# A change to a kernel

A Trainium2 kernel in raw Bass. Each change is traced through the code before it is run; then its result is given, and at the end why.

## The inputs

From the reference program:

~~~python
D_MODEL = 1024
BATCH = 1
SEQ = 1024
DEPTH = 1
DEC_BATCH = 1
DEC_SEQ = 64
PAST_LEN = 512
CHUNK = 64
HEAD_DIM = 64
A_HEADS = 8
A_KV = 2
IDX_HEADS = 4
IDX_DIM = 64
TOPK_MAX = 256
Q_BLOCK = 128
B_HEADS = 8
B_KV = 2
WINDOW = 128
W_CHUNKS = WINDOW // CHUNK
A_WIDTH = A_HEADS * HEAD_DIM
B_WIDTH = B_HEADS * HEAD_DIM
N_BUCKETS = 32
MAX_DISTANCE = 1024
EPS = 1e-6
NEG = -1e30
COL_NAMES = ('a_q', 'a_k', 'a_v', 'a_z', 'i_q', 'i_k', 'i_w', 'b_q', 'b_k', 'b_v', 'b_z', 'g_a', 'g_b')
COL_SIZES = (A_WIDTH, A_KV * HEAD_DIM, A_KV * HEAD_DIM, A_WIDTH, IDX_HEADS * IDX_DIM, IDX_DIM, IDX_HEADS,
             B_WIDTH, B_KV * HEAD_DIM, B_KV * HEAD_DIM, B_WIDTH, D_MODEL, D_MODEL)
IN_WIDTH = sum(COL_SIZES)
kernel_name = 'hybrid_dsa_swa_stream_step'
_drawn_inputs = setup_inputs
def setup_inputs(seed: int = 0) -> dict:
    key = jax.random.key(seed)
    ks = jax.random.split(key, 22)
    f32 = jnp.float32
    def nrm(k, shape, s=1.0):
        return s * jax.random.normal(k, shape, f32)
    wc = min(WINDOW, PAST_LEN)
    return {
        'x_prompt': nrm(ks[0], (BATCH, SEQ, D_MODEL)),
        'x_sample': nrm(ks[1], (DEC_BATCH, DEC_SEQ, D_MODEL)),
        'cache_a_k': nrm(ks[2], (DEPTH, DEC_BATCH, PAST_LEN, A_KV, HEAD_DIM)),
        'cache_a_v': nrm(ks[3], (DEPTH, DEC_BATCH, PAST_LEN, A_KV, HEAD_DIM)),
        'cache_a_ik': nrm(ks[4], (DEPTH, DEC_BATCH, PAST_LEN, IDX_DIM)),
        'cache_b_k': nrm(ks[5], (DEPTH, DEC_BATCH, wc, B_KV, HEAD_DIM)),
        'cache_b_v': nrm(ks[6], (DEPTH, DEC_BATCH, wc, B_KV, HEAD_DIM)),
        'c_prompt': nrm(ks[7], (BATCH, D_MODEL)),
        'c_sample': nrm(ks[8], (DEC_BATCH, D_MODEL)),
        'norm_g': 1.0 + nrm(ks[9], (DEPTH, D_MODEL), 0.05),
        'w_ada': nrm(ks[10], (DEPTH, D_MODEL, 3 * D_MODEL), 0.5 * D_MODEL ** -0.5),
        'b_ada': nrm(ks[11], (DEPTH, 3 * D_MODEL), 0.01),
        'w_in': nrm(ks[12], (DEPTH, D_MODEL, IN_WIDTH), D_MODEL ** -0.5),
        'a_q_norm': 1.0 + nrm(ks[13], (DEPTH, HEAD_DIM), 0.05),
        'a_k_norm': 1.0 + nrm(ks[14], (DEPTH, HEAD_DIM), 0.05),
        'b_q_norm': 1.0 + nrm(ks[15], (DEPTH, HEAD_DIM), 0.05),
        'b_k_norm': 1.0 + nrm(ks[16], (DEPTH, HEAD_DIM), 0.05),
        'b_sinks': nrm(ks[17], (DEPTH, B_HEADS)),
        'rel_bias': nrm(ks[18], (N_BUCKETS, A_HEADS + B_HEADS), 0.5),
        'w_oa': nrm(ks[19], (DEPTH, A_WIDTH, D_MODEL), A_WIDTH ** -0.5),
        'w_ob': nrm(ks[20], (DEPTH, B_WIDTH, D_MODEL), B_WIDTH ** -0.5),
        'w_out': nrm(ks[21], (DEPTH, D_MODEL, D_MODEL), D_MODEL ** -0.5),
    }
def setup_inputs(seed=0):
    import zlib
    import numpy as np
    out = dict(_drawn_inputs(seed))
    spreads = {}
    factors = {'cache_a_k': 5.068,
     'cache_a_v': 3.998,
     'cache_a_ik': 4.492,
     'b_ada': 4.099,
     'a_q_norm': 8.0,
     'b_q_norm': 43.38,
     'b_sinks': 64.0,
     'rel_bias': 6.302}
    for name, (base, spread) in spreads.items():
        noise = np.random.default_rng([zlib.crc32(name.encode()), seed]).standard_normal(out[name].shape)
        drawn = base * np.exp(spread * noise) if base else spread * noise
        out[name] = jnp.asarray(drawn.astype(out[name].dtype))
    for name, factor in factors.items():
        out[name] = (out[name] * factor).astype(out[name].dtype)
    return out
~~~

## The kernel

This version passes the check below. Parts that the changes do not touch are left out, as marked.

~~~python
import concourse.bass as bass
from concourse import mybir
from contextlib import ExitStack
F32 = mybir.dt.float32
F32R = mybir.dt.float32r
BF16 = mybir.dt.bfloat16
I32 = mybir.dt.int32
ALU = mybir.AluOpType
ACT = mybir.ActivationFunctionType
AX = mybir.AxisListType
D = 1024
KD = D // 128
SEQ, DEC, PAST, WIN = 1024, 64, 512, 128
TOK = SEQ + DEC
NT = SEQ // 128 + 1
SAMPLE = NT - 1
HD = 64
# ... lines 18 to 28 left out
def rows_of(t):
    return DEC if t == SAMPLE else 128
# ... lines 31 to 34 left out
def build_program(nc, t):
    ctx = ExitStack()
    with ctx:
        def at(name, shape, dt, offset):
            return nc.alloc_sbuf_tensor_at(name, shape, dt, offset=SBUF0 + offset)
        def sem(name):
            return ctx.enter_context(nc.semaphore(name))
        PS = ctx.enter_context(nc.psum_tensor("PS", [128, 8, 512], F32))
        def bank(b):
            return PS[:, b, :]
        HH = at("HH", [128, KD, TOK], F32R, 0)
        HL = at("HL", [128, KD, TOK], F32R, 34816)
        WB = 69632
# ... lines 48 to 50 left out
        XB = WB + 65536 + 8192
        XT = at("XT", [128, KD, TOK], F32, XB)
        IQT = at("IQT", [128, 4, TOK], F32R, XB)
        IKT = at("IKT", [128, 2, SEQ], F32R, XB + 17408)
        IKTS = at("IKTS", [128, 2, PAST + DEC], F32R, XB + 25600)
# ... lines 56 to 59 left out
        MASK = at("MASK", [128, 5184], BF16, XB + 24448)
# ... lines 61 to 84 left out
        IDF = small("IDF", [128, 128])
        IDR = small("IDR", [128, 128], F32R)
        IDB = small("IDB", [128, 128], BF16)
        GAM = small("GAM", [128, 4, HD])
        SINK = small("SINK", [128, 8])
        NSINK = small("NSINK", [128, 8])
# ... lines 91 to 106 left out
        NM = small("NM", [128, 2, 8])
        DEN = small("DEN", [128, 2, 8])
        ES = small("ES", [128, 2, 8])
        SD = small("SD", [128, 8])
        RDEN = small("RDEN", [128, 2, 8])
# ... lines 112 to 120 left out
        BTA = at("BTA", [128, 8, 1024], F32, 0)
        BTB = at("BTB", [128, 8, 256], F32, 32768)
        KTA = at("KTA", [128, 2, 2, SEQ], F32R, 40960)
        KTAS = at("KTAS", [128, 2, 2, PAST + DEC], F32R, 57344)
        QKV = at("QKV", [128, 2, NAT_W], F32, WB)
# ... lines 126 to 131 stand in the diff
        KTBS = at("KTBS", [128, 2, 2, WIN + DEC], F32R, 118784)
        VA = at("VA", [128, 8, 128], F32, 121856)
# ... lines 134 to 136 left out
        XNB = at("XNB", [128, 20, HD], F32, XB + 8192)
        XG = at("XG", [128, 20, HD], F32, XB + 13312)
# ... lines 139 to 141 left out
        RDT = at("RDT", [8, 2, 128], F32, 133632)
        PT = [at("PT0", [128, 1024], F32, SCB + 8192), at("PT1", [128, 1024], F32, SCB + 12288),
              at("PT2", [128, 1024], F32, XB + 18432)]
        KSC = at("KSC", [128, 2, 4, HD], F32R, SCB + 16384)
# ... lines 146 to 170 left out
        gz = nc.dram_tensor("gz", [3 * D, TOK], F32).ap()
        rdd = nc.dram_tensor("rdd", [2 * NT, 8, 128], F32).ap()
        attd = nc.dram_tensor("attd", [D, TOK], F32).ap()
        btad = nc.dram_tensor("btad", [128, 8, 1024], F32).ap()
        btbd = nc.dram_tensor("btbd", [128, 8, 256], F32).ap()
# ... lines 176 to 231 left out
        kva_in = sem("kva_in")
        kvb_in = sem("kvb_in")
# ... lines 234 to 240 stand in the diff
        xn4_ready = sem("xn4_ready")
        qs_hi = sem("qs_hi")
# ... lines 243 to 247 left out
        qk_pe = sem("qk_pe")
        min_done = sem("min_done")
# ... lines 250 to 252 left out
        tev_act = sem("tev_act")
        pv_pe = sem("pv_pe")
# ... lines 255 to 261 stand in the diff
        att_out = [sem(f"att_out{i}") for i in range(2)]
        z_in = [sem(f"z_in{i}") for i in range(3)]
        uq_in = [sem(f"uq_in{i}") for i in range(2)]
        az_hi = sem("az_hi")
        az_lo = sem("az_lo")
# ... lines 267 to 285 left out
        for tt in range(2, NT):
            SOFF[tt] = o
            o += keys_of(tt)
        MOFF = {}
        o = 0
        for tt in range(NT):
            MOFF[tt] = o
            o += keys_of(tt)
        PARTS = [(0, 128), (128, 512), (512, TOK)]
        SQ_ACT = (1, 3, 4, 5, 6, 7)
        HORDER = [(f, part) for f in range(2) for part in range(3)]
        W_HI = {4: 8, 5: 12}
        GK = KD + 1
        def tcols(tt):
            return slice(128 * tt, 128 * tt + rows_of(tt))
# ... lines 301 to 323 left out
        ITEMS = NT + PAST // 128
        EARLY_ROUNDS = 8
# ... lines 326 to 335 stand in the diff
            return keys_b(tt) if br else keys_of(tt)
        S0, S1 = -23, NU + 9
        TP = {s: [] for s in range(S0, S1)}
        for s in range(S0, S1):
            if 0 <= s - 2 < NU:
                for j in range((unit_keys(s - 2) + 511) // 512):
                    TP[s].append(("P", s - 2, j))
        for tt in range(NT):
# ... lines 344 to 350 left out
        for g in range(2 * NT):
            TP[GEND[g] + 2].append(("R", g, 0))
# ... lines 353 to 355 left out
        assert all(TQ[n][1] == ("Q", 0, n) for n in range(EARLY_T))
        PREP0 = {16 * (tt - 1): tt for tt in range(NT)}
# ... lines 358 to 364 stand in the diff
            return tt + 1 + (tt >= SAMPLE - 1) + (tt >= SAMPLE)
        EV = []
        for q, (_, x) in enumerate(TQ):
            if x[0] == "P" and unit_keys(x[1]) > 512:
# ... lines 369 to 373 left out
        def wait_evacs(eng, q):
            v, a = evacs(q)
            if v:
                eng.wait_ge(tev_dve, v)
            if a:
                eng.wait_ge(tev_act, a)
        def wait_evac(eng, q):
            eng.wait_ge(tev_dve if EV[q] == "V" else tev_act, evacs(q)[EV[q] == "S"])
        def last_t(u):
            return TIDX[("P", u, (unit_keys(u) + 511) // 512 - 1)]
        def t_evac(eng, copy, x, done):
            q = TIDX[x]
            eng.wait_ge(tr_pe, q + 1)
# ... lines 387 to 393 stand in the diff
                    eng.wait_ge(pv_pe, (u - 3) // 2 + 1)
                if full:
                    last = copy(dst[:, 0:full, 0:r], src[:, 0:full, 0:r])
                if part:
                    last = copy(dst[0:part, full, 0:r], src[0:part, full, 0:r])
            elif x[0] == "Q":
                if x[1] == 1:
                    eng.wait_ge(min_done, 8)
# ... lines 402 to 413 stand in the diff
                elif x[1] == SAMPLE:
                    dst = KTBS[:, :, :, WIN:WIN + DEC] if x[2] else KTAS[:, :, :, PAST:PAST + DEC]
                else:
                    dst = (KTB if x[2] else KTA)[:, :, :, tcols(x[1])]
                r = rows_of(x[1]) if x[0] == "K" else 128
                last = copy(dst, bank(4 + q % 2).rearrange("p (a b n) -> p a b n", a=2, b=2)[:, :, :, 0:r])
            last.then_inc(done, 1)
        def rsqrt_chain(link, out, ss, v, i, tmp, scale):
# ... lines 422 to 443 left out
        def _(sp):
# ... lines 445 to 467 left out
            def xn_load(tt):
                src = t["x_sample"] if tt == SAMPLE else t["x_prompt"][tcols(tt), :]
                sp.dma_start(XNAT[tt][0:rows_of(tt), :], src).then_inc(x_in[tt], 16)
# ... lines 471 to 510 left out
            for p, (c, j, w) in enumerate(PIECES):
# ... lines 512 to 537 left out
                if c == NCH - 1 and j == 0:
# ... lines 539 to 543 left out
                    for tt in range(2):
                        sp.dma_start(QKV[:, tt, :], snat[tcols(tt), :]).then_inc(qkv_in[tt], 16)
                    for dst, src in ((t["pa_v"], snat[0:SEQ, 640:768]), (t["sa_v"], snat[SEQ:TOK, 640:768]),
# ... lines 547 to 550 left out
                        sp.dma_start(dst, src).then_inc(copy_out, 16)
                if c == NCH - 1 and j == 9:
                    sp.wait_ge(bias_out, 16 * 5)
                    sp.wait_ge(lo_done, KD * NCH)
                    sp.dma_start(BT0[:], btad[:, :, 896:1024]).then_inc(kva_in, 16)
                    sp.wait_ge(mask_done, NT)
                    sp.dma_start(VA0[:], snat[0:128, 640:768]).then_inc(kva_in, 16)
                if c == NCH - 1 and j == 8:
                    sp.wait_ge(xn4_ready, 1)
                    sp.dma_start(t["pa_k"][tcols(0), :], XNB[:, 8:10, :]).then_inc(k_out, 16)
            sp.wait_ge(piece_pe, NP)
            vp = snat[0:SEQ, :].rearrange("(n p) c -> p n c", p=128)
            sp.dma_start(BTB[:], btbd).then_inc(kvb_in, 16)
            sp.dma_start(VB[:], vp[:, :, 1408:1536]).then_inc(kvb_in, 16)
            sp.dma_start(BTA[:, :, 768:1024], btad[:, :, 768:1024]).then_inc(kvc_in, 16)
            sp.dma_start(VA[:], vp[:, :, 640:768]).then_inc(kvc_in, 16)
            for dst, src in ((CK[:, 0:4, :], t["cache_ak"].rearrange("(n p) c -> p n c", p=128)), (CK[:, 4, :], t["cache_bk"]),
# ... lines 568 to 570 left out
                sp.dma_start(dst, src).then_inc(rest_in, 16)
# ... lines 572 to 582 left out
            def z_load(g):
                for i in range(2):
                    sp.wait_ge(att_out[i], 16 * min(3 * (g + 1), NT))
                g0, gn = GROUPS[g]
                sp.dma_start(ZST[g][:], att_v[:, :, g0:g0 + gn]).then_inc(z_in[g], 16)
            def g_load(i):
                j, g = OPROJ[i]
                g0, gn = GROUPS[g]
                for b in range(2):
                    sp.dma_start(GT[:, (i + 2) % 3, b, 0:gn], gz[D * (1 + b) + 128 * j:D * (1 + b) + 128 * (j + 1), g0:g0 + gn]).then_inc(g_in[i % 3], 16)
            def early_loads():
                sp.wait_ge(qs_lo, NT)
# ... lines 595 to 606 stand in the diff
                    g_load(0)
                if s == 13:
                    sp.dma_start(BTA[:, :, 0:768], btad[:, :, 0:768]).then_inc(bta_in, 16)
                tt = prep(s, LOAD_AT)
                if tt is not None and tt >= 2:
                    sp.wait_ge(xg_ready, tt - 1)
                    sp.dma_start(QKV[0:rows_of(tt), tt % 2, :], snat[tcols(tt), :]).then_inc(qkv_in[tt % 2], 16)
                if s in RD_AT:
                    g = RD_AT[s]
                    r = rows_of(g // 2)
# ... lines 617 to 637 stand in the diff
                    if tt >= 1:
                        sp.wait_ge(xn4_ready, tt + 1)
                        dst = t["sa_k"] if tt == SAMPLE else t["pa_k"][tcols(tt), :]
                        sp.dma_start(dst, XNB[0:r, 8:10, :]).then_inc(k_out, 16)
                    if tt == SAMPLE:
                        sp.dma_start(t["sb_k"][WIN - DEC:WIN, :], XNB[0:r, 18:20, :]).then_inc(k_out, 16)
                    if tt == SAMPLE - 1:
                        sp.dma_start(t["pb_k"], XNB[0:r, 18:20, :]).then_inc(k_out, 16)
                if s in OUT_AT:
                    g = OUT_AT[s]
                    tt, br = g // 2, g % 2
# ... lines 649 to 652 left out
            for i in range(3 * KD):
# ... lines 654 to 658 left out
                if i == 6:
                    sp.wait_ge(gated_out, 64)
                    for b in range(2):
                        sp.dma_start(GATE[:, b, :], bass.AP(gated.tensor, D * b, [[0, 128], [1, D]])).then_inc(gate_in, 16)
# ... lines 663 to 674 left out
            def x_load(i):
# ... lines 676 to 680 left out
                src = t["x_sample"] if tt == SAMPLE else t["x_prompt"][tcols(tt), :]
                sp.dma_start(XR[0:rows_of(tt), i % 3, :], src[:, YW * c:YW * (c + 1)]).then_inc(xr_in[i % 3], 16)
# ... lines 683 to 705 left out
        def _(pool):
# ... lines 707 to 738 left out
            for p, (c, j, w) in enumerate(PIECES):
                if c == 1:
                    continue
                if w[0] == "z":
# ... lines 743 to 747 left out
                    nc.gpsimd.tensor_tensor(STG[:, q % 3, 0:gn], ZS[:, z % 2, 0:gn], ZC[:, z % 2, 0:gn], ALU.mult).then_inc(z_pool, 1)
# ... lines 749 to 756 left out
            for s in range(S0, S1):
                tt = prep(s, NORM_AT)
                if tt is not None:
# ... lines 760 to 766 left out
                    last.then_inc(xg_ready, 1)
                    pool.wait_ge(xg_ready, tt + 1)
# ... lines 769 to 771 left out
                    nc.gpsimd.tensor_tensor(XNB[0:r, :, :], XG[0:r, :, :],
                                            RYQ[0:r, 20 * tt:20 * tt + 20].unsqueeze(2).broadcast_to([r, 20, HD]), ALU.mult).then_inc(xn4_ready, 1)
                tt = prep(s, SPLIT_AT)
                if tt is not None:
# ... lines 776 to 778 left out
                    for br in range(2):
# ... lines 780 to 782 left out
                        for d in range(2):
                            last = nc.gpsimd.tensor_tensor(KS[0:r, 2 * br:2 * br + 2, d, :], XG[0:r, 10 * br + 8:10 * br + 10, :],
                                                           ry[:, 8:10].unsqueeze(2).broadcast_to([r, 2, HD]), ALU.mult)
                    last.then_inc(qs_hi, 1)
                    pool.wait_ge(qs_hi, tt + 1)
                    for br in range(2):
                        nc.gpsimd.tensor_tensor(QS[0:r, 8 * br:8 * br + 8, 1, :], XNB[0:r, 10 * br:10 * br + 8, :],
                                                QS[0:r, 8 * br:8 * br + 8, 0, :].bitcast(F32), ALU.subtract)
                    for b in range(2):
                        for br in range(2):
# ... lines 793 to 799 stand in the diff
                    r = rows_of(g // 2)
                    pool.wait_ge(att_done, g + 1)
                    pool.wait_ge(rb_in, 32 * (g + 1))
                    z = ATS[:, g % 2, :, 0:r]
                    nc.gpsimd.tensor_tensor(z, z, RB[:, :, 0:r], ALU.mult).then_inc(zr_done, 1)
# ... lines 805 to 825 left out
            for i in range(NYC * NT):
# ... lines 827 to 834 left out
                nc.gpsimd.tensor_tensor(YO[0:r, i % 3, :], YT[0:r, i % 3, :], XR[0:r, i % 3, :], ALU.add).then_inc(y_add, 1)
        @block.scalar
        def _(act):
# ... lines 838 to 859 left out
            for q in range(2 * NT):
                tt, half = q // 2, q % 2
# ... lines 862 to 894 left out
            def relus(tt):
                for h in range(4):
                    n = SHEADS.index((tt, h))
                    r, nk = rows_of(tt), keys_of(tt)
# ... lines 899 to 915 left out
            for i in range(ITEMS + 1):
# ... lines 917 to 929 left out
                if i >= 1:
# ... lines 931 to 943 left out
                    nc.scalar.activation(dst, bank(3)[:, 0:256].rearrange("p (h n) -> p h n", h=2)[:, :, 0:r], ACT.Copy).then_inc(idx_tev, 1)
# ... lines 945 to 947 left out
            def bias_table(j):
# ... lines 949 to 953 left out
                nc.scalar.dma_start(dst[:, :, cols].rearrange("p h j -> h p j"),
                                    bass.AP(bvd.tensor, first, [[BIAS_L, 8], [-1, 128], [1, 256]])).then_inc(bias_out, 16)
            for p, (c, j, w) in enumerate(PIECES):
# ... lines 957 to 964 left out
                else:
                    gn = GROUPS[w[2]][1]
                    if w[0] == "g":
                        nc.scalar.activation(STG[:, q % 3, 0:gn], bank(pbank(p))[:, 0:gn], ACT.Sigmoid).then_inc(piece_ev, 1)
                    else:
# ... lines 970 to 973 left out
                        nc.scalar.activation(ZC[:, z % 2, 0:gn], bank(pbank(p))[:, 0:gn], ACT.Copy).then_inc(piece_ev, 1)
                        if z == GK:
                            act.wait_ge(wgate_pe, GK)
                            nc.scalar.activation(GSB[:], bank(6)[:, 0:D // 4], ACT.Copy).then_inc(gate_sb, 1)
                if j < KD:
                    w_hi(KD * (c + 1) + j)
                if c == 2 and j < 5:
# ... lines 981 to 987 stand in the diff
                nc.scalar.activation(ZH[:, ks, g0:g0 + gn], ZST[g][:, ks, :], ACT.Copy).then_inc(az_hi, 1)
            for s in range(S0, S1):
                if s == 0:
                    nc.scalar.activation(ES[:, 1, :], IDF[:, 0:8], ACT.Exp)
# ... lines 992 to 1022 stand in the diff
                        act.wait_ge(tr_pe, TIDX[("C", i - 1, 0)] + 1)
# ... lines 1024 to 1033 stand in the diff
                j, g = OPROJ[i]
                g0, gn = GROUPS[g]
# ... lines 1036 to 1043 stand in the diff
                    nc.scalar.activation(WOH[j % 2][:], ORAW[:, j % 2, :, :], ACT.Copy).then_inc(ow_hi, 1)
                if g == 1 and 2 <= j < 6:
# ... lines 1046 to 1053 left out
        def _(dve):
            V = nc.vector
            steps = [0]
            def link(ins):
                steps[0] += 1
                ins.then_inc(dve_step, 1)
                dve.wait_ge(dve_step, steps[0])
# ... lines 1061 to 1064 left out
            V.tensor_tensor(CSIL[:, :, 0:2], CS[:], CG[:], ALU.mult).then_inc(c_ready, 1)
            dve.wait_ge(ss_set, 1)
            for a, b in ((0, 4), (4, NT)):
# ... lines 1068 to 1076 left out
                for tt in range(a, b):
                    r = rows_of(tt)
                    V.tensor_scalar(XNAT[tt][0:r, :], XNAT[tt][0:r, :], RY[0:r, tt:tt + 1], None, ALU.mult).then_inc(xn_ready, 1)
# ... lines 1080 to 1082 left out
            V.tensor_copy(IDB[:], IDF[:]).then_inc(ident_ready, 1)
            V.tensor_scalar(NSINK[:], SINK[:], -1.0, None, ALU.mult)
            V.memset(SSQ[:], 1.0)
            for i in range(3):
                n = min(512, BIAS_L - 512 * i)
                dve.wait_ge(bias_pe, i + 1)
                V.tensor_scalar(BV[:, 512 * i:512 * i + n], bank((4, 5, 7)[i])[0:16, 0:n], -1.0, None, ALU.mult).then_inc(bias_sb, 1)
            def modulation(f):
                ks = slice(4 * f, 4 * f + 4)
                dve.wait_ge(ada_done, f + 1)
                V.tensor_copy(MROW[:, f, :], bank(2 + f)[:, 0:256]).then_inc(mrow_ready, 1)
# ... lines 1094 to 1104 left out
            def h_low(q, n):
                f, part = HORDER[q]
# ... lines 1107 to 1131 left out
            def scores(tt):
                r, nk = rows_of(tt), keys_of(tt)
# ... lines 1134 to 1144 left out
                if tt != SAMPLE:
                    dve.wait_ge(acc_done, SHEADS.index((tt, 3)) + 1)
# ... lines 1147 to 1165 left out
            def mask(tt):
                r, nk = rows_of(tt), keys_of(tt)
                V.tensor_scalar(MASK[0:r, MOFF[tt]:MOFF[tt] + nk], SC[0:r, SOFF[tt]:SOFF[tt] + nk],
                                -2.0e38, NEG_BIG, ALU.is_gt, ALU.mult).then_inc(mask_done, 1)
# ... lines 1170 to 1174 left out
            dve.wait_ge(acc_done, SHEADS.index((SAMPLE - 1, 3)) + 1)
# ... lines 1176 to 1178 left out
            for tt in range(2):
                nk = keys_of(tt)
                link(V.memset(MASK[:, MOFF[tt]:MOFF[tt] + nk], 0.0))
                V.memset(MASK[0:CHUNK, MOFF[tt] + nk - CHUNK:MOFF[tt] + nk], NEG_BIG).then_inc(mask_done, 1)
# ... lines 1183 to 1188 left out
            rsqrt_chain(link, RYQ[:], SSQ[:], RVQ[:], RIQ[:], RTQ[:], 1.0 / HD)
            ry = RYQ[:].rearrange("p (t h) -> p t h", h=10)[:, :, 0:8]
# ... lines 1191 to 1206 stand in the diff
                    for i in range(3):
                        dve.wait_ge(stg_out[i], 16 * NST[i])
# ... lines 1209 to 1265 stand in the diff
                j, g = OPROJ[i]
                gn = GROUPS[g][1]
# ... lines 1268 to 1271 left out
                V.tensor_tensor(TM[:, i % 2, 0, 0:gn], bank(2 * (i % 2))[:, 0:gn], GT[:, (i + 2) % 3, 0, 0:gn], ALU.mult)
                link(V.tensor_tensor(TM[:, i % 2, 1, 0:gn], bank(2 * (i % 2) + 1)[:, 0:gn], GT[:, (i + 2) % 3, 1, 0:gn], ALU.mult))
                V.tensor_tensor(TM[:, i % 2, 2, 0:gn], TM[:, i % 2, 0, 0:gn], TM[:, i % 2, 1, 0:gn], ALU.add).then_inc(m_dve, 1)
# ... lines 1275 to 1278 left out
            for i in range(NYC * NT):
# ... lines 1280 to 1284 left out
                V.tensor_tensor(YT[0:r, i % 3, :], bank(4 + i % 3)[0:r, 0:YW],
                                GATE[0:r, int(tt == SAMPLE), YW * c:YW * (c + 1)], ALU.mult).then_inc(y_mul, 1)
        @block.tensor
        def _(pe):
            T = nc.tensor
# ... lines 1290 to 1305 left out
            def project(i, f):
                r = rows_of(i)
                part = [q for q in range(3) if PARTS[q][1] >= 128 * i + r][0]
                pe.wait_ge(lo_done, 4 * (f + 1))
                pe.wait_ge(hl_done, 12 * f + 4 * part + 4)
# ... lines 1311 to 1361 left out
            def score_head(tt, h):
                r, nk = rows_of(tt), keys_of(tt)
                keys = IKTS if tt == SAMPLE else IKT
# ... lines 1365 to 1398 left out
            def score(tt, p):
                for h in range(4):
                    if h == 0:
                        if p is not None:
                            piece(p, [0])
                        pe.wait_ge(idx_tev, ITEMS if tt == SAMPLE else tt + 1)
# ... lines 1405 to 1435 left out
            score(SAMPLE, NT)
            def transposes(x):
                q = TIDX[x]
                if q >= 2:
                    wait_evac(pe, q - 2)
                out = bank(4 + q % 2)
# ... lines 1442 to 1456 stand in the diff
                        pe.wait_ge(cache_lo, x[1] + 1)
                        src = [KSC[:, kv, 2 * p:2 * p + 2, :] for kv in range(2) for p in range(2)]
                    else:
                        r = rows_of(x[1])
                        pe.wait_ge(qs_lo, x[1] + 1)
                        if x[0] == "Q":
                            src = [QS[0:r, 4 * x[2] + b, :, :] for b in range(4)]
                        else:
                            src = [KS[0:r, 2 * x[2] + kv, 2 * p:2 * p + 2, :] for kv in range(2) for p in range(2)]
# ... lines 1466 to 1476 left out
            for s in range(S0, S1):
# ... lines 1478 to 1483 left out
                if s == 32:
                    pe.wait_ge(rest_in, 96)
# ... lines 1486 to 1492 stand in the diff
                        pe.wait_ge(min_done, u - 1)
                    if br == 0:
# ... lines 1495 to 1508 stand in the diff
                        transposes(x)
# ... lines 1510 to 1516 stand in the diff
                        pe.wait_ge(att_done, g - 1)
                    kb = (nk + 127) // 128
                    for b in range(kb):
                        m = min(128, nk - 128 * b)
                        for kv in range(2):
                            half = slice(HD * kv, HD * (kv + 1))
                            if br == 0:
                                v = VAS[0:m, b, half] if tt == SAMPLE else VA[0:m, b, half] if tt else VA0[:, half]
                            else:
                                v = VBS[0:m, b, half] if tt == SAMPLE else VB[0:m, max(tt - 1, 0) + b, half]
                            last = T.matmul(PS[half, 6 + br, 128 * h:128 * h + r], v, PT[(u + kv) % 3][0:m, 128 * b:128 * b + r],
                                            start=(b == 0), stop=(b == kb - 1))
                    last.then_inc(pv_pe, 1)
            for i in range(3 * KD):
                j, g = OPROJ[i]
# ... lines 1532 to 1542 stand in the diff
                last.then_inc(o_pe, 1)
            for i in range(NYC * NT):
# ... lines 1545 to 1606 left out
~~~

## The check

Each version is built for the chip and then run in the instruction-level simulator with its race detector on. The run must end, and the outputs must be finite and agree with the reference within bounds. A version can fail by a data race, a semaphore race, a deadlock, NaN or inf, wrong values, a read of memory that it has not written, or a refusal by the build. The simulator fills memory that was never written with NaN and refuses most reads of bytes that still belong to an earlier tile. The race detector takes semaphore waits and drains, with what follows from them, as order. Queue order serves between TensorE's matmuls and transposes, except in the row-tile case below; on another engine it does not order a compute instruction's write after an earlier compute instruction's read, whatever the distance. It also counts as data races, when nothing orders them, two engines on one PSUM bank and 32-partition quadrant, reads included; two matmuls from different row tiles of one tiling mode into one bank and quadrant; and two Pool instructions in which different Q7 cores both read or both write the same 16 partitions, the cores being counted from each operand's start partition. A wait on an engine's compute instruction covers its earlier compute instructions. Most reads of SBUF or PSUM bytes last written under another tensor's name are refused, padding included.

## Change 1, to the kernel above

~~~diff
--- before.py
+++ after.py
@@ -126,6 +126,12 @@
         QS = at("QS", [128, 16, 2, HD], F32R, WB + 12288)
         KS = at("KS", [128, 4, 4, HD], F32R, WB + 20480)
         QT = [at("QT0", [128, 16, 128], F32R, WB + 24576), at("QT1", [128, 16, 128], F32R, WB + 65536)]
+        QTP = at("QTP", [128, 16, DEC], F32R, WB + 24576)
+        BTAP = at("BTAP", [128, 4, PAST + DEC], F32, 23552)
+        BTBP = at("BTBP", [128, 4, WIN + DEC], F32, 121856)
+        IDP = at("IDP", [DEC, 2, DEC], BF16, 66560)
+        SINKP = at("SINKP", [128, 4], F32, 66816)
+        NSINKP = at("NSINKP", [128, 4], F32, 66848)
         BT0 = at("BT0", [128, 8, 128], F32, WB + 65536)
         VA0 = at("VA0", [128, 128], F32, SCB + 18432)
         KTB = at("KTB", [128, 2, 2, SEQ], F32R, 102400)
@@ -234,7 +240,8 @@
         kvc_in = sem("kvc_in")
         rest_in = sem("rest_in")
         bta_in = sem("bta_in")
-        zt_in = [sem(f"zt_in{i}") for i in range(2)]
+        btp_in = sem("btp_in")
+        zt_in = sem("zt_in")
         qkv_in = [sem(f"qkv_in{i}") for i in range(2)]
         rms_ready = sem("rms_ready")
         xg_ready = sem("xg_ready")
@@ -255,7 +262,7 @@
         sink_sum = sem("sink_sum")
         sink_act = sem("sink_act")
         rden_done = sem("rden_done")
-        rdd_out = [sem(f"rdd_out{i}") for i in range(2)]
+        rdd_out = sem("rdd_out")
         rb_in = sem("rb_in")
         zr_done = sem("zr_done")
         att_done = sem("att_done")
@@ -326,10 +333,14 @@
         SCORED = [tt for tt in range(2, NT)]
         SHEADS = [(tt, h) for tt in SCORED for h in range(4)]
         HEADS = [4 * (i % 2) + i // 2 for i in range(8)]
-        UNITS = [(0, br, h) for br in range(2) for h in HEADS]
-        UNITS += [(tt, br, HEADS[2 * i + n]) for tt in range(1, NT) for i in range(4) for br in range(2) for n in range(2)]
+        SPAIRS = [0, 2, 1, 3]
+        UNITS = [(tt, br, h) for tt in range(NT) for br in range(2) for h in (SPAIRS if tt == SAMPLE else HEADS)]
+        NU = len(UNITS)
+        U8 = 16 * SAMPLE
         GEND = [max(u for u, x in enumerate(UNITS) if x[:2] == (g // 2, g % 2)) + 1 for g in range(2 * NT)]
-        NU = len(UNITS)
+        AZ = [(0, 0), (1, 0), (0, 1), (1, 1), (2, 0), (2, 1)]
+        def nh(tt):
+            return 4 if tt == SAMPLE else 8
         OPROJ = [(0, 0), (0, 1), (1, 0), (1, 1), (0, 2), (1, 2)] + [(j, g) for j in range(2, KD) for g in range(3)]
         def unit_keys(u):
             tt, br, _ = UNITS[u]
@@ -358,7 +369,8 @@
         CACHE_STEP = {16 * (2 + i): i for i in range(5)}
         LOAD_AT, NORM_AT, SPLIT_AT = -7, -5, 2
         RD_AT, RB_AT, FIN_AT = ({GEND[g] + d: g for g in range(2 * NT)} for d in (1, 3, 4))
-        ZR_AT, OUT_AT = ({GEND[g] + (d if g < 2 * NT - 1 else e): g for g in range(2 * NT)} for d, e in ((7, 6), (8, 7)))
+        ZR_AT, OUT_AT = ({GEND[g] + (d if g < 2 * NT - 1 else e): g for g in range(2 * NT)} for d, e in ((7, 5), (8, 6)))
+        SINK_AT = {GEND[2 * tt + 1]: tt for tt in range(NT)}
         def prep(s, after):
             return PREP0.get(s - after)
         def k_stores(tt):
@@ -387,7 +399,7 @@
             src = bank(4 + q % 2).rearrange("p (b n) -> p b n", b=4)
             if x[0] == "P":
                 u, j = x[1], x[2]
-                r, nk = rows_of(UNITS[u][0]), unit_keys(u) - 512 * j
+                r, nk = 128, unit_keys(u) - 512 * j
                 full, part = min(4, nk // 128), nk % 128 if nk < 512 else 0
                 dst = PT[u % 3][:, 512 * j:512 * (j + 1)].rearrange("p (b n) -> p b n", b=4)
                 if u >= 3:
@@ -402,12 +414,12 @@
                 if x[1] >= 2:
                     eng.wait_ge(qk_pe, 16 * (x[1] - 1))
                 r = rows_of(x[1])
-                last = copy(QT[x[1] % 2][:, 4 * x[2]:4 * x[2] + 4, 0:r], src[:, :, 0:r])
+                last = copy(QTP[:, 4 * x[2]:4 * x[2] + 4, :] if x[1] == SAMPLE else QT[x[1] % 2][:, 4 * x[2]:4 * x[2] + 4, :], src[:, :, 0:r])
             elif x[0] == "R":
-                g, r = x[1], rows_of(x[1] // 2)
+                g, n = x[1], nh(x[1] // 2)
                 if g >= 2:
-                    eng.wait_ge(rdd_out[g % 2], 16 * (g // 2))
-                last = copy(RDT[:, g % 2, 0:r], src[0:8, 0, 0:r])
+                    eng.wait_ge(rdd_out, 16 * (g - 1))
+                last = copy(RDT[0:n, g % 2, :], src[0:n, 0, :])
             else:
                 if x[0] == "C":
                     dst = KTAS[:, :, :, 128 * x[1]:128 * (x[1] + 1)] if x[1] < 4 else KTBS[:, :, :, 0:WIN]
@@ -595,12 +607,23 @@
                 sp.wait_ge(tr_pe, TIDX[("K", SAMPLE, 1)] + 1)
                 sp.wait_ge(k_out, 16 * k_stores(SAMPLE))
                 sp.wait_ge(xn4_ready, NT)
-                z_load(0)
                 z_load(1)
                 for j in range(2):
                     o_load(j)
             for s in range(S0, S1):
-                if s == NU - 14:
+                if s == U8 - 8:
+                    sp.wait_ge(min_done, U8 - 8)
+                    for i in range(2):
+                        sp.dma_start(BTAP[DEC * i:DEC * (i + 1), :, :], btad.rearrange("p (a b) j -> p a b j", b=2)[0:DEC, :, i, 384:384 + PAST + DEC]
+                                     ).then_inc(btp_in, 16)
+                    sp.wait_ge(xg_ready, NT)
+                    z_load(0)
+                if s == U8 - 4:
+                    sp.wait_ge(pv_pe, (U8 - 8) // 2)
+                    for i in range(2):
+                        sp.dma_start(BTBP[DEC * i:DEC * (i + 1), :, :], btbd.rearrange("p (a b) j -> p a b j", b=2)[0:DEC, :, i, 0:WIN + DEC]
+                                     ).then_inc(btp_in, 16)
+                if s == U8:
                     early_loads()
                 if s == NU + 1:
                     sp.wait_ge(exp_done, NU)
@@ -617,21 +640,21 @@
                     if g >= 2:
                         sp.wait_ge(att_out[g % 2], 16 * (g // 2))
                     sp.dma_start(ATS[:, g % 2, :, 0:r],
-                                 gz[512 * (g % 2):512 * (g % 2) + 512, tcols(g // 2)].rearrange("(b p) n -> p b n", p=128)).then_inc(zt_in[g % 2], 16)
+                                 gz[512 * (g % 2):512 * (g % 2) + 512, tcols(g // 2)].rearrange("(b p) n -> p b n", p=128)).then_inc(zt_in, 16)
                 if s in RB_AT:
                     g = RB_AT[s]
-                    r = rows_of(g // 2)
+                    n = nh(g // 2)
                     wait_evac(sp, TIDX[("R", g, 0)])
-                    sp.dma_start(rdd[g, :, 0:r], RDT[:, g % 2, 0:r]).then_inc(rdd_out[g % 2], 16)
+                    sp.dma_start(rdd[g, 0:n, :], RDT[0:n, g % 2, :]).then_inc(rdd_out, 16)
                 if s - 1 in RB_AT:
                     g = RB_AT[s - 1]
                     r = rows_of(g // 2)
-                    sp.wait_ge(rdd_out[g % 2], 16 * (g // 2 + 1))
+                    sp.wait_ge(rdd_out, 16 * (g + 1))
                     if g >= 1:
                         sp.wait_ge(zr_done, g)
                     for kv in range(2):
                         sp.dma_start(RB[HD * kv:HD * (kv + 1), :, 0:r],
-                                     bass.AP(rdd.tensor, 1024 * g + 512 * kv, [[0, HD], [128, 4], [1, r]])).then_inc(rb_in, 16)
+                                     bass.AP(rdd.tensor, 1024 * g + 4 * r * kv, [[0, HD], [r, 4], [1, r]])).then_inc(rb_in, 16)
                 tt = prep(s, SPLIT_AT)
                 if tt is not None:
                     r = rows_of(tt)
@@ -793,7 +816,7 @@
                             last = nc.gpsimd.tensor_tensor(KS[0:r, 2 * br:2 * br + 2, 2 + b, :], XNB[0:r, 10 * br + 8:10 * br + 10, :],
                                                            KS[0:r, 2 * br:2 * br + 2, 0, :].bitcast(F32), ALU.subtract)
                     last.then_inc(qs_lo, 1)
-                if s == NU + 2:
+                if s == NU - 1:
                     wo_low(0)
                 if s in ZR_AT:
                     g = ZR_AT[s]
@@ -981,7 +1004,8 @@
                     bias_table(j)
                 if c == NCH - 1 and j == 9:
                     t_evac(act, nc.scalar.copy, TQ[1][1], tev_act)
-            def attention_high(g, half):
+            def attention_high(q):
+                g, half = AZ[q]
                 g0, gn = GROUPS[g]
                 act.wait_ge(z_in[g], 16)
                 ks = slice(4 * half, 4 * half + 4)
@@ -992,31 +1016,37 @@
                     act.wait_ge(mask_done, NT)
                 if s == 32:
                     act.wait_ge(rest_in, 96)
+                if s == NU:
+                    act.wait_ge(sink_sum, NT)
+                    nc.scalar.activation(ES[:, 0, 0:4], SD[:, 0:4], ACT.Exp).then_inc(sink_act, 1)
                 for x in TP[s]:
                     if EV[TIDX[x]] == "S" and TIDX[x] != 1:
                         t_evac(act, nc.scalar.copy, x, tev_act)
                 if 0 <= s < NU:
                     u = s
                     tt, br, h = UNITS[u]
-                    r, nk = rows_of(tt), unit_keys(u)
+                    r, nk = 128, unit_keys(u)
                     act.wait_ge(min_done, u + 1)
-                    if h == 0 and tt >= 1:
-                        act.wait_ge(rden_done, 2 * tt + br - 1)
                     if u >= 3:
                         act.wait_ge(tr_pe, last_t(u - 3) + 1)
                     nc.scalar.activation(PB[u % 3][0:r, 0:nk], LG[u % 2][0:r, 0:nk], ACT.Exp, scale=-1.0,
                                          bias=NM[0:r, br, h:h + 1], accum_out=DEN[0:r, br, h:h + 1]).then_inc(exp_done, 1)
-                if s == NU - 3:
+                if s == U8:
+                    act.wait_ge(min_done, U8 - 8)
+                    attention_high(0)
+                if s == U8 + 4:
+                    attention_high(1)
+                if s == U8 + 5:
                     act.wait_ge(oraw_in[0], 16)
-                    act.wait_ge(qk_pe, NU - 16)
+                    act.wait_ge(qk_pe, U8)
                     nc.scalar.activation(WOH[0][:], ORAW[:, 0, :, :], ACT.Copy).then_inc(ow_hi, 1)
-                if s in (NU - 1, NU + 1):
-                    act.wait_ge(min_done, NU - 8)
-                    attention_high(0, int(s == NU + 1))
-                if s % 16 == 0 and 16 <= s <= NU:
-                    g = s // 16 - 1
-                    act.wait_ge(sink_sum, g + 1)
-                    nc.scalar.activation(ES[0:rows_of(g), 0, :], SD[0:rows_of(g), :], ACT.Exp).then_inc(sink_act, 1)
+                if s in SINK_AT and s < NU:
+                    tt = SINK_AT[s]
+                    act.wait_ge(sink_sum, tt + 1)
+                    nc.scalar.activation(ES[:, 0, :], SD[:], ACT.Exp).then_inc(sink_act, 1)
+                if s == NU + 1:
+                    act.wait_ge(min_done, NU)
+                    attention_high(2)
                 if s in CACHE_STEP:
                     i = CACHE_STEP[s]
                     if i >= 1:
@@ -1024,10 +1054,8 @@
                     for d in range(2):
                         last = nc.scalar.activation(KSC[:, :, d, :], CK[:, i, :].rearrange("p (h d) -> p h d", h=2), ACT.Copy)
                     last.then_inc(cache_hi, 1)
-            act.wait_ge(min_done, NU)
             act.wait_ge(pv_pe, NU // 2)
-            for half in range(2):
-                attention_high(1, half)
+            attention_high(3)
             act.wait_ge(oraw_in[1], 16)
             nc.scalar.activation(WOH[1][:], ORAW[:, 1, :, :], ACT.Copy).then_inc(ow_hi, 1)
             for i in range(3 * KD):
@@ -1036,8 +1064,8 @@
                 act.wait_ge(m_dve, i + 1)
                 nc.scalar.activation(MH[:, j, g0:g0 + gn], TM[:, i % 2, 2, 0:gn], ACT.Copy).then_inc(m_hi, 1)
                 if i == 1:
-                    for half in range(2):
-                        attention_high(2, half)
+                    for q in range(4, 6):
+                        attention_high(q)
                 if g == 2 and j + 2 < KD:
                     act.wait_ge(oraw_in[j % 2], 16 * (j // 2 + 2))
                     act.wait_ge(o_pe, i + 1)
@@ -1191,16 +1219,12 @@
             V.tensor_scalar(ry, ry, -HD ** -0.5, None, ALU.mult).then_inc(rms_ready, 1)
             pick_rounds((SAMPLE,), KSEL_S // 8, 3)
             def attention_low(q):
-                g, ks = q // 2, slice(4 * (q % 2), 4 * (q % 2) + 4)
+                g, half = AZ[q]
+                ks = slice(4 * half, 4 * half + 4)
                 g0, gn = GROUPS[g]
                 dve.wait_ge(az_hi, q + 1)
                 V.tensor_tensor(ZL[:, ks, g0:g0 + gn], ZST[g][:, ks, :], ZH[:, ks, g0:g0 + gn].bitcast(F32), ALU.subtract).then_inc(az_lo, 1)
             for s in range(S0, S1):
-                if s == NU + 2:
-                    dve.wait_ge(qk_pe, NU)
-                    attention_low(0)
-                if s == NU + 4:
-                    attention_low(1)
                 if s == 0:
                     dve.wait_ge(gated_out, 64)
                     dve.wait_ge(kva_in, 32)
@@ -1209,57 +1233,73 @@
                     dve.wait_ge(mask_done, NT)
                 if s == 6:
                     dve.wait_ge(kvb_in, 32)
+                    for i in range(2):
+                        V.tensor_copy(IDP[:, i, :], IDF[0:DEC, 0:DEC])
+                        half = slice(DEC * i, DEC * (i + 1))
+                        V.tensor_copy(SINKP[half, :], SINK[half, :].rearrange("p (a b) -> p a b", b=2)[:, :, i])
+                        V.tensor_scalar(NSINKP[half, :], SINK[half, :].rearrange("p (a b) -> p a b", b=2)[:, :, i], -1.0, None, ALU.mult)
                     V.memset(BTB[0:CHUNK, :, 192:256], NEG_BIG)
                     link(V.memset(BTB[CHUNK:128, :, 0:64], NEG_BIG))
                 if s == 16:
                     dve.wait_ge(kvc_in, 32)
                 if s == 32:
                     dve.wait_ge(bta_in, 16)
+                if s == U8:
+                    dve.wait_ge(btp_in, 64)
                 if 0 <= s < NU:
                     u = s
                     tt, br, h = UNITS[u]
-                    r, nk = rows_of(tt), unit_keys(u)
+                    r, nk = 128, unit_keys(u)
                     if br == 0:
-                        j0 = 384 if tt == SAMPLE else 896 - 128 * tt
-                        bias, init = BTA[0:r, h, j0:j0 + nk] if tt else BT0[:, h, :], 3.0e38
+                        j0 = 896 - 128 * tt
+                        bias = BTAP[:, h, :] if tt == SAMPLE else BTA[:, h, j0:j0 + nk] if tt else BT0[:, h, :]
+                        init = 3.0e38
                     else:
                         j0 = 128 if tt == 0 else 0
-                        bias, init = BTB[0:r, h, j0:j0 + nk], NSINK[0:r, h:h + 1]
+                        bias = BTBP[:, h, :] if tt == SAMPLE else BTB[:, h, j0:j0 + nk]
+                        init = (NSINKP if tt == SAMPLE else NSINK)[:, h:h + 1]
                     dve.wait_ge(qk_pe, u + 1)
                     if u >= 2:
                         dve.wait_ge(exp_done, u - 1)
                     v = PS[0:r, 2 * (u % 2):2 * (u % 2) + 2, :].rearrange("p b n -> p (b n)")[:, 0:nk]
                     V.tensor_tensor_reduce(out=LG[u % 2][0:r, 0:nk], in0=v, in1=bias, scale=1.0, scalar=init,
                                            op0=ALU.add, op1=ALU.min, accum_out=NM[0:r, br, h:h + 1]).then_inc(min_done, 1)
-                if s % 16 == 0 and 16 <= s <= NU:
-                    g = s // 16 - 1
-                    r = rows_of(g)
-                    dve.wait_ge(min_done, 16 * (g + 1))
-                    if g >= 1:
-                        dve.wait_ge(sink_act, g)
-                    V.tensor_tensor(SD[0:r, :], NM[0:r, 1, :], SINK[0:r, :], ALU.add).then_inc(sink_sum, 1)
+                if s in SINK_AT:
+                    tt = SINK_AT[s]
+                    n = nh(tt)
+                    dve.wait_ge(min_done, GEND[2 * tt + 1])
+                    if tt >= 1:
+                        dve.wait_ge(sink_act, tt)
+                    V.tensor_tensor(SD[:, 0:n], NM[:, 1, 0:n], (SINKP if tt == SAMPLE else SINK)[:], ALU.add).then_inc(sink_sum, 1)
                 for x in TP[s]:
                     if EV[TIDX[x]] == "V":
                         t_evac(dve, V.tensor_copy, x, tev_dve)
                 if s in RD_AT:
                     g = RD_AT[s]
                     tt, br = g // 2, g % 2
-                    r = rows_of(tt)
+                    n = nh(tt)
                     dve.wait_ge(exp_done, GEND[g])
                     if br:
                         dve.wait_ge(sink_act, tt + 1)
-                        link(V.tensor_tensor(DEN[0:r, 1, :], DEN[0:r, 1, :], ES[0:r, 0, :], ALU.add))
+                        link(V.tensor_tensor(DEN[:, 1, 0:n], DEN[:, 1, 0:n], ES[:, 0, 0:n], ALU.add))
                     if g >= 2:
                         dve.wait_ge(tr_pe, TIDX[("R", g - 2, 0)] + 1)
-                    V.reciprocal(RDEN[0:r, br, :], DEN[0:r, br, :]).then_inc(rden_done, 1)
+                    V.reciprocal(RDEN[:, br, 0:n], DEN[:, br, 0:n]).then_inc(rden_done, 1)
                 if s in FIN_AT:
                     g = FIN_AT[s]
                     r = rows_of(g // 2)
                     dve.wait_ge(pv_pe, GEND[g] // 2)
-                    dve.wait_ge(zt_in[g % 2], 16 * (g // 2 + 1))
+                    dve.wait_ge(zt_in, 16 * (g + 1))
                     z = ATS[:, g % 2, :, 0:r]
-                    V.tensor_tensor(z, bank(6 + g % 2).rearrange("p (b n) -> p b n", b=4)[:, :, 0:r], z, ALU.mult).then_inc(att_done, 1)
-            attention_low(2)
+                    V.tensor_tensor(z, bank(6 + g % 2)[:, 0:4 * r].rearrange("p (b n) -> p b n", b=4), z, ALU.mult).then_inc(att_done, 1)
+                if s == U8 + 2:
+                    dve.wait_ge(qk_pe, U8 - 8)
+                    attention_low(0)
+                if s == U8 + 6:
+                    attention_low(1)
+                if s == NU + 2:
+                    dve.wait_ge(qk_pe, NU)
+                    attention_low(2)
             dve.wait_ge(zr_done, 2 * NT)
             attention_low(3)
             for i in range(3 * KD):
@@ -1442,15 +1482,15 @@
                 if x[0] == "P":
                     u = x[1]
                     tt = UNITS[u][0]
-                    r, nk = rows_of(tt), unit_keys(u)
+                    r, nk = 128, unit_keys(u)
                     pe.wait_ge(exp_done, u + 1)
                     for b in range(4 * x[2], min(4 * x[2] + 4, (nk + 127) // 128)):
                         m = min(128, nk - 128 * b)
                         last = T.transpose(out[0:m, 128 * (b % 4):128 * (b % 4) + r], PB[u % 3][0:r, 128 * b:128 * b + m], IDF[0:r, 0:r])
                 elif x[0] == "R":
-                    g, r = x[1], rows_of(x[1] // 2)
+                    g, n = x[1], nh(x[1] // 2)
                     pe.wait_ge(rden_done, g + 1)
-                    last = T.transpose(out[0:8, 0:r], RDEN[0:r, g % 2, :], IDF[0:r, 0:r])
+                    last = T.transpose(out[0:n, 0:128], RDEN[:, g % 2, 0:n], IDF[:])
                 else:
                     if x[0] == "C":
                         r = 128
@@ -1486,7 +1526,7 @@
                 if 0 <= s < NU:
                     u = s
                     tt, br, h = UNITS[u]
-                    r, nk = rows_of(tt), unit_keys(u)
+                    nk = unit_keys(u)
                     if h == 0:
                         wait_evacs(pe, TIDX[("K", tt, 1)])
                     if u >= 2:
@@ -1495,14 +1535,18 @@
                         keys, k0 = (KTAS if tt == SAMPLE else KTA), 0
                     else:
                         keys, k0 = (KTBS, 0) if tt == SAMPLE else (KTB, 128 * max(tt - 1, 0))
+                    q = QTP[:, 8 * br + 2 * h:8 * br + 2 * h + 2, :].rearrange("p a n -> p (a n)") if tt == SAMPLE else QT[tt % 2][:, 8 * br + h, :]
+                    ident = IDP[:].rearrange("p a n -> p (a n)") if tt == SAMPLE else IDB[:]
+                    kv = h // 2 if tt == SAMPLE else h // 4
                     for b in range(0, nk, 512):
                         m = min(512, nk - b)
-                        out = PS[0:r, 2 * (u % 2) + b // 512, 0:m]
+                        out = PS[:, 2 * (u % 2) + b // 512, 0:m]
                         for part in range(2):
-                            last = T.matmul(out, QT[tt % 2][:, 8 * br + h, 0:r], keys[:, h // 4, part, k0 + b:k0 + b + m],
+                            last = T.matmul(out, q, keys[:, kv, part, k0 + b:k0 + b + m],
                                             start=(part == 0), stop=(part == 1 and br == 1))
                         if br == 0:
-                            last = T.matmul(out, IDB[0:r, 0:r], MASK[0:r, MOFF[tt] + b:MOFF[tt] + b + m], start=False, stop=True)
+                            r = rows_of(tt)
+                            last = T.matmul(out, ident, MASK[0:r, MOFF[tt] + b:MOFF[tt] + b + m], start=False, stop=True)
                     last.then_inc(qk_pe, 1)
                 for x in TP[s]:
                     if TIDX[x] >= EARLY_T:
@@ -1510,7 +1554,7 @@
                 if 0 <= s - 3 < NU and s % 2 == 0:
                     u = s - 4
                     tt, br, h = UNITS[u]
-                    r, nk = rows_of(tt), unit_keys(u)
+                    r, nk = 128, unit_keys(u)
                     wait_evacs(pe, last_t(u + 1))
                     g = 2 * tt + br
                     if h == 0 and g >= 2:
@@ -1532,11 +1576,13 @@
                 g0, gn = GROUPS[g]
                 if g == 0:
                     pe.wait_ge(ow_lo, j + 1)
-                if j == 0:
-                    pe.wait_ge(az_lo, 2 * (g + 1))
+                if i < 2:
+                    pe.wait_ge(min_done, NU)
                 if i >= 2:
                     pe.wait_ge(m_dve, i - 1)
                 for b in range(2):
+                    if j == 0:
+                        pe.wait_ge(az_lo, AZ.index((g, b)) + 1)
                     for k in range(4 * b, 4 * b + 4):
                         last = three(bank(2 * (i % 2) + b)[:, 0:gn], WOH[j % 2][:, k, :], WOL[j % 2][:, k, :],
                                      ZH[:, k, g0:g0 + gn], ZL[:, k, g0:g0 + gn], k == 4 * b, k == 4 * b + 3)
~~~

### Trace

1. The hunks, in order.
- Allocations: QTP (on QT0), BTAP (on BTA), BTBP (on VA), IDP, SINKP, NSINKP.
- Semaphores: `btp_in` added; `zt_in` and `rdd_out` go from two each to one each.
- Schedule: `UNITS` runs one branch at a time, with four head pairs per branch for SAMPLE. `U8`, `AZ`, `nh` and `SINK_AT` are new; `ZR_AT`/`OUT_AT` shift for the last group.
- Evacuations: r=128; Q goes to QTP; R has n rows.
- SP: BTAP/BTBP loads, earlier `z_load(0)`, merged semaphores, new RB pattern.
- Pool: `wo_low(0)` earlier.
- ACT: the `rden_done` wait goes, sink exps move, `attention_high` follows AZ.
- DVE: IDP/SINKP/NSINKP writes, packed biases, sink sums, FIN slice, `attention_low` moved.
- PE: packed q, ident and kv; waits in the o-projection.

2. Schedule numbers. Tiles 0..7 take 16 units each, so GEND[g]=8(g+1) for g≤15 and U8=128. SAMPLE gives GEND[16]=132 and GEND[17]=136=NU. RD_AT is GEND+1, RB_AT GEND+3, FIN_AT GEND+4. OUT_AT is GEND+8, or GEND+6 for g=17.

3. Space. BTAP is 4*576*4=9216 bytes, 23552..32768, inside BTA. Does its load overtake BTA reads? The last BTA units are 112..119, and `sp.wait_ge(min_done, U8 - 8)` asks for 120. BTBP is 3072 bytes, 121856..124928, over VA; VA is last read by the PV of units 112..119, and `pv_pe` 60 covers those 60 pairs. KTAS ends at 57344+9216=66560, where IDP starts; IDP's 256 bytes end at 66816, SINKP at 66832, and NSINKP runs 66848..66864, below WB=69632. HL's PE readers end before DVE step 6: `piece_pe` NP precedes the `kvb_in` loads. Closed.

4. QTP. The Q evacuation waits `qk_pe` 16*7=112, past tile 6, QT0's last user. All 16 heads by 64 columns are written under QTP before PE reads them. IDP is read by PE at unit 128, after the `min_done` wait of that unit; the DVE writes at step 6 precede those. SINKP and NSINKP precede the `link` in the same block, which covers earlier DVE work.

5. Packed arithmetic. Row half i of pair h is head 2h+i, kv=h//2. SPAIRS 0,2,1,3 pairs kv 0 with kv 1, as PV needs. PV writes columns 128h..128h+127 for h=0,1, i.e. 256 columns, and FIN reads `[:, 0:4 * r]` with r=64. The call uses the h of the even unit (0 or 1), so the columns agree. RDT has four rows of 128, eight heads of 64 in DRAM; RB reads from 256*kv with stride 64. The ident stationary is [64,128] and MASK has 64 rows: logits land on both halves. Values close.

6. Removed `rden_done` wait. Can ACT overwrite DEN before the reciprocal reads it? For g=14 the reciprocal is at DVE step 121 and the next writer is unit 128, which waits `min_done` 129. For g=15 they are step 129 and unit 132. The later min covers the earlier reciprocal. Closed.

7. Sink path. At s=128 DVE sums after unit 128 and ACT exps after its unit 128; DVE step 129 waits `sink_act` 8. NM[1] is next written at unit 132, after that wait. At s=136 ACT waits `sink_sum` 9, which DVE issues after `sink_act` 8 and its own `min_done` 136. No cycle.

8. Attention splits. The lines placing ZH, ZL and ZST are left out. AZ runs half 0 of groups 0 and 1 first; half 1 waits `min_done` NU in ACT and `qk_pe` NU in DVE. PE waits AZ.index+1: 1 and 3 for (0,0),(0,1), then 2 and 4 for group 1, 5 and 6 for group 2. ACT at 128 needs `z_in[0]`, loaded at SP step 124, and `z_in[1]` is issued at SP step 128: no deadlock shows.

9. Merged `rdd_out`. SP issues store g, then one step later waits 16*(g+1) before any store g+1. The evacuation wait 16*(g-1) therefore is met before store g-1 is even issued, so no other increments can make it. One count serves here.

10. `btp_in` has four loads and one wait at 64, the total; `rb_in` likewise reaches 32*(g+1) before the next pair, since SP waits `zr_done` g first, and Pool raises that only after its `rb_in` wait. Closed.

11. Merged `zt_in`. SP issues the load of gz for group g at RD_AT[g] with `.then_inc(zt_in, 16)`; DVE waits `dve.wait_ge(zt_in, 16 * (g + 1))` at FIN_AT[g]. Is load g always complete before load g+1 is issued?
- g=0: RD 9, OUT 16, RD of g=1 at 17. OUT stores ATS after group 0's multiply chain; its own wait lines (649–652) are left out, but that store needs the finished ATS, hence FIN's wait. A middle g=7: RD 65, OUT 72, next RD 73, the same order.
- g=15: load 15 is issued at SP step 129; FIN is at DVE step 132; OUT is at 136. Load 16 is issued at 133, three steps before OUT 15.

12. What stands on SP between 129 and 133? Step 131 waits the evacuation of R15 and stores rdd. Step 132 waits `rdd_out` 256 and `zr_done` 15, i.e. groups 0..14. Step 133 waits `att_out[0]` 128, the store of group 14. None of these follows the whole of load 15: R15 comes from DEN, its store, though issued behind load 15 on the SP queue, has 8 rows and so runs on at most 8 of load 15's 16 engines, and group 14's chain used load 14. DVE's FIN 15 itself is not waited for by SP until after load 16 is issued.

So loads 15 and 16 can be in flight together on one semaphore. DVE's wait for 256 starts from 240 after load 14; it can be met by a mixture of increments of load 15 and load 16. The Trainium skill's DMA page says a later DMA's early engine completions can fill the count when two in flight share one semaphore, and that completion is not FIFO per issuing engine. Sharing the SP queue therefore does not close this.

13. Does the same happen once more? Load 17 is at step 137; OUT 16 is at 140. SP at 136 waits `zr_done` 16 and at 137 `att_out[1]` 128, the store of group 15, issued at 136 after load 16. FIN 16's wait for 272 cannot be met by load 17, since that store and load 16 both run on all 16 engines and each engine's increment for the store lands only after its earlier writes. The parity pair removed in the diff kept neighbouring loads apart; eight-step groups no longer need it, but the load of the first four-step SAMPLE group, group 16, does.

14. Weighing. The packing, aliases and sink order close on printed lines. The one fault found is the shared `zt_in` count around groups 15 and 16. The absent order is structural, independent of timing, so the race detector should report a wait that different increments can meet; any data race on ATS would be its consequence. The forecast is a semaphore race at DVE's FIN wait for group 15.

Verdict before the run: it fails with a semaphore race (chance of passing: 13 in 100).

### Result

The version failed with a semaphore race.

~~~text
SemaphoreRace: SP (I-865) increments semaphore 192:zt_in from 256 to 272 and is not ordered after DVE (I-5293)'s wait for it >= 256, which can be met by SP (I-857) (incremented it to 256) and also by this update: on hardware the wait may pass after either.
~~~

## Trying a fix

Steps 11 and 12 found this fault: SP I-857 is load 15 (to 256), SP I-865 load 16 (256 to 272), and DVE I-5293 group 15's FIN wait. Restoring the parity pair mends it; `rdd_out` may stay merged, as step 9 holds.

~~~diff
--- before.py
+++ after.py
@@ -242,5 +242,5 @@
         bta_in = sem("bta_in")
         btp_in = sem("btp_in")
-        zt_in = sem("zt_in")
+        zt_in = [sem(f"zt_in{i}") for i in range(2)]
         qkv_in = [sem(f"qkv_in{i}") for i in range(2)]
         rms_ready = sem("rms_ready")
@@ -641,5 +641,5 @@
                         sp.wait_ge(att_out[g % 2], 16 * (g // 2))
                     sp.dma_start(ATS[:, g % 2, :, 0:r],
-                                 gz[512 * (g % 2):512 * (g % 2) + 512, tcols(g // 2)].rearrange("(b p) n -> p b n", p=128)).then_inc(zt_in, 16)
+                                 gz[512 * (g % 2):512 * (g % 2) + 512, tcols(g // 2)].rearrange("(b p) n -> p b n", p=128)).then_inc(zt_in[g % 2], 16)
                 if s in RB_AT:
                     g = RB_AT[s]
@@ -1290,5 +1290,5 @@
                     r = rows_of(g // 2)
                     dve.wait_ge(pv_pe, GEND[g] // 2)
-                    dve.wait_ge(zt_in, 16 * (g + 1))
+                    dve.wait_ge(zt_in[g % 2], 16 * (g // 2 + 1))
                     z = ATS[:, g % 2, :, 0:r]
                     V.tensor_tensor(z, bank(6 + g % 2)[:, 0:4 * r].rearrange("p (b n) -> p b n", b=4), z, ALU.mult).then_inc(att_done, 1)
~~~

Loads 15 and 16 now count apart. Load g+2 follows `att_out[g % 2]` for group g, whose store follows FIN g, so no later increment can meet that wait. One semaphore is added, leaving these families at the original four. No data path changes. The remaining risk is a fault hidden behind this one, chiefly in the SAMPLE groups or the early attention splits, where ZST, ZH and ZL placements are left out. Chance of passing: 80 in 100.

The patched version passed the check.

The pass confirms that the parity pair cures the fault, and that `rdd_out` may stay merged; the patched version was not run on a chip. It adds one semaphore and gives up only the merging of `zt_in`. The forecast's four holds only with `btp_in` counted; `zt_in` and `rdd_out` alone are now three, against four before the change. The forecast's "whose store follows FIN g" rests on left-out lines 649 to 652.

## Why change 1 failed

An increment must be ordered after a wait that it could also satisfy, or after the increments which that wait counts. The rule comes from the message and from how waits for at least a count are judged. Load 16 is ordered after neither: nothing that SP waits for between loads 15 and 16 follows DVE's wait for 256 or the completion of load 15. Before the change, the parity pair kept neighbouring loads on separate counts.

A chip is exposed too: the Trainium skill's DMA page says completions of a later DMA can fill a shared count and reports stale data in such a case. For this kernel that is not run.

The trace in hindsight. Steps 11 and 12 decided it. A statement of step 8 is false, "`z_in[0]`, loaded at SP step 124": `z_load(0)` stands under `if s == U8 - 8`, which is step 120. The deadlock finding there is unaffected. Step 9's closing of the single `rdd_out` is borne out, since the patched version keeps it merged and passes. Step 8 worked around left-out lines for ZH, ZL and ZST.

To carry over. When DMA semaphores are merged into one, check at every group, the shortest above all, that before the next load is issued the issuing engine waits either for something that follows the consumer's wait or for the completion of the loads which that wait counts.
